# A change to a kernel

A Trainium2 kernel in raw Bass. Each change is traced through the code before it is run; then its result is given, and at the end why.

## The inputs

From the reference program:

~~~python
D_MODEL = 1024
BATCH = 1
SEQ = 512
DEPTH = 2
A_HEADS = 4
A_DK = 128
A_DV = 128
A_KD = A_HEADS * A_DK
A_WIDTH = A_HEADS * A_DV
A_CHUNK = 64
B_Q_HEADS = 8
B_KV_HEADS = 2
B_HEAD_DIM = 64
B_WIDTH = B_Q_HEADS * B_HEAD_DIM
B_KV_WIDTH = B_KV_HEADS * B_HEAD_DIM
WINDOW = 128
ROPE_DIM = B_HEAD_DIM // 4
ROPE_THETA = 500000.0
AB_IN_WIDTH = 2 * A_KD + 2 * A_WIDTH + B_WIDTH + 2 * B_KV_WIDTH
AB_OUT_WIDTH = A_WIDTH + B_WIDTH
POOL_WINDOWS = (2, 4, 8, 16)
POOL_GROUPS = 4
POOL_GROUP = D_MODEL // POOL_GROUPS
D_FF = 2816
CONV_WIDTH = 3
N_EVEN = (DEPTH + 1) // 2
N_ODD = DEPTH // 2
ALPHA = (2.0 * DEPTH) ** 0.25
BETA = (8.0 * DEPTH) ** -0.25
LN_EPS = 1e-5
RMS_EPS = 1e-6
F32 = jnp.float32
CTX_LEN = 256
GRID_W = 64
N_EVEN_2 = (DEPTH + 1) // 2
N_ODD_2 = DEPTH // 2
N_MOD = 6
EPS = 1e-6
MIX_WIDTH = D_MODEL
FOURIER_WIDTH = MIX_WIDTH // 2
FOURIER_GROUPS = 4
FOURIER_GROUP_DIM = FOURIER_WIDTH // FOURIER_GROUPS
GLA_HEADS = 4
GLA_DV = GLA_VAL_WIDTH // GLA_HEADS
def setup_inputs(seed=0):
    out = dict(first_inputs(seed))
    for name, value in second_inputs(seed + 1).items():
        if name != "x":
            out[name + "_2"] = value
    return out
def setup_inputs(seed=0):
    import zlib
    import numpy as np
    out = dict(_drawn_inputs(seed))
    spreads = {}
    factors = {'hgrn_norm_g': 8.0,
     'attn_sinks': 8.0,
     'pool_scale': 8.0,
     'ffn_conv_b': 8.0,
     'g_norm_mix_2': 3.739,
     'g_norm_ffn_2': 3.175,
     'g_norm_final_2': 2.723,
     'g_gla_out_2': 7.183,
     'g_q_2': 8.0,
     'g_k_2': 8.0,
     'b_ffn_conv_2': 3.739}
    for name, (base, spread) in spreads.items():
        noise = np.random.default_rng([zlib.crc32(name.encode()), seed]).standard_normal(out[name].shape)
        drawn = base * np.exp(spread * noise) if base else spread * noise
        out[name] = __import__('jax').numpy.asarray(drawn.astype(out[name].dtype))
    for name, factor in factors.items():
        out[name] = (out[name] * factor).astype(out[name].dtype)
    return out
~~~

## The kernel

This version passes the check below. Parts that the changes do not touch are left out, as marked.

~~~python
from contextlib import ExitStack
import itertools
import numpy as np
import concourse.bass as bass
from concourse import mybir
F32 = mybir.dt.float32
F32R = mybir.dt.float32r
I32 = mybir.dt.int32
U8 = mybir.dt.uint8
ALU = mybir.AluOpType
ACT = mybir.ActivationFunctionType
AX = mybir.AxisListType
P = 128
D = 1024
KD = D // P
# ... lines 16 to 21 stand in the diff
FG = FT // 2
NMOD = 6 * KD
JOB_RING, IN1_RING = 3, 2
# ... lines 25 to 27 left out
LN_EPS, RMS_EPS, EPS = 1e-5, 1e-6, 1e-6
NEG = -1.0e30
TWO_PI = 2.0 * np.pi
LATS = slice(CTX, TALL)
WIDE = 2
WINDOW = 16
GROUPS = 4
STRIP = 2 * P + WINDOW
HEAD_ORDER = [0, 2, 4, 6, 1, 3, 5, 7]
# ... lines 37 to 44 stand in the diff
        at += n
    return table, at
SMALL, SMALL_COLS = _small_table()
def _order():
    order, base = [], {}
    def run(label, name, first, n, kt=KD):
# ... lines 51 to 53 left out
        for half in range(2):
# ... lines 55 to 88 left out
def bank_release(g):
    before = g - 4 if in_four(g) else g - 2
    return (RELEASE[before],) if before >= 0 else ()
def segments(tokens):
    both = [(0, CTX, 0), (CTX, LAT, 1)]
    return both if tokens == TALL else both[1:]
class Signals:
# ... lines 96 to 103 left out
    def tick(self, name, key=None, step=1):
        sem = self.sem(name)
        self.count[name] += step
        assert (name, key) not in self.made, (name, key)
        self.made[name, key] = self.count[name]
        return sem, step
    def seen(self, name, key=None):
        return self.sem(name), self.table[name, key] if self.table else 1
class Place:
    def __init__(self, nc, at, tag=""):
        self.nc, self.at, self.tag = nc, at, tag
# ... lines 115 to 120 left out
class Kernel:
    def __init__(self, nc, ctx, ins, out, table):
        self.nc, self.ins, self.out = nc, ins, out
        signals = Signals(nc, ctx, table)
        self.tick, self.seen, self.made = signals.tick, signals.seen, signals.made
# ... lines 126 to 136 left out
        self.ones = sb("ones", [P, P])
# ... lines 138 to 146 left out
        self.rstd = sb("rstd", [P, TALL])
        tmps = Place(nc, sb.at)
        self.tmp = [sb(f"tmp{i}", [P, LAT]) for i in range(2)]
        self.ps = ctx.enter_context(nc.psum_tensor("ps", [P, 8, BANK], F32))
        at = sb.at
# ... lines 152 to 156 left out
        first = Place(nc, at)
# ... lines 158 to 203 left out
        self.gcombs = [ev(f"gcomb{i}", [P, 2 * TALL])[:, :] for i in (1, 2, 3)]
        self.v2 = self.gtop[:, :].rearrange("p (t c) -> p t c", c=4 * P)
        fo = Place(nc, self.h_lo_at + 4 * 4 * TALL)
# ... lines 207 to 219 stand in the diff
        self.aturn, self.ao = self.mean, an("ao", [P, 5, LAT])
    def col(self, name, i=0, n=1):
        at = SMALL[name][0] + i
        return self.small[:, at:at + n]
    def mod(self, block, layer, m, f, seg=1):
        at = slice(m * KD + f, m * KD + f + 1)
# ... lines 226 to 230 left out
def sp_fetch(k, g):
    if g >= len(ORDER):
        return
    name, n, kt = ORDER[g]
    s, sp = g % 2, k.nc.sync
    if g >= 2:
        sp.wait_ge(*k.seen("w_lo", g - 2))
    sp.dma_start(k.w_raw[s][:, 0:kt * P], k.ins[name][n, :, :]).then_inc(*k.tick(f"w_load{s}", g, 16))
def act_split(k, g):
    if g >= len(ORDER):
        return
    s, w, act = g % 2, ORDER[g][2] * P, k.nc.scalar
    act.wait_ge(*k.seen(f"w_load{s}", g))
    if g >= 2:
        act.wait_ge(*k.seen("product", g - 2))
    act.activation(k.w_hi[s][:, 0:w], k.w_raw[s][:, 0:w], ACT.Copy).then_inc(*k.tick("w_hi", g))
# ... lines 247 to 253 left out
def pe_product(k, g, tokens, hi, lo, ready=(), place=None, free=(), part=None):
    s, kt, pe = g % 2, ORDER[g][2], k.nc.tensor
    part = range(kt) if part is None else part
    if 0 in part:
        pe.wait_ge(*k.seen("w_lo", g))
        for key in free or bank_release(g):
            pe.wait_ge(*k.seen(*key))
# ... lines 261 to 272 left out
def pe_pair(k, g, tokens, hi, lo, ready, free=None, apart=False):
    pe = k.nc.tensor
    for step in range(KD + PAIR_LAG):
        for t, c in ((g, step), (g + 1, step - PAIR_LAG)):
            if not 0 <= c < KD:
                continue
            if c == 0:
                pe.wait_ge(*k.seen("w_lo", t))
                for key in bank_release(t):
                    pe.wait_ge(*k.seen(*key))
# ... lines 283 to 296 left out
def act_keep(k, g, dst, tokens):
    act, s = k.nc.scalar, g % 2
    act.wait_ge(*k.seen("product", g))
    for t0, tn, bank in segments(tokens):
        t0 -= TALL - tokens
        last = act.activation(dst[:, t0:t0 + tn], k.ps[:, 2 * s + bank, 0:tn], ACT.Copy)
    last.then_inc(*k.tick("kept", g))
# ... lines 304 to 306 left out
    for t0, tn, bank in segments(tokens):
        x = k.x[:, f, t0:t0 + tn]
        last = dve.scalar_tensor_tensor(x, k.ps[:, product_bank(g, bank), 0:tn], gates[bank], x, ALU.mult, ALU.add)
# ... lines 310 to 314 left out
        self.key = (block, layer, f)
# ... lines 316 to 318 left out
def _spread(jobs, weights):
    slots, total, done, n, before = [], sum(weights), 0, 0, 0
    work = sum(len(j.vectors) for j in jobs)
    for w in weights:
        before += w
        first = n
# ... lines 325 to 333 left out
    at = (2 * layer + half) * (2 * FG + KD) + (2 * FG if down else 0)
# ... lines 335 to 341 left out
def sp_job_fetch(k, jobs, n):
    if n >= len(jobs):
        return
    job, sp = jobs[n], k.nc.sync
    if jobs is not START and n >= job_ring(jobs):
        sp.wait_ge(*k.seen("mods", jobs[n - job_ring(jobs)].key))
# ... lines 348 to 351 left out
def dve_job(k, jobs, n):
    job, dve = jobs[n], k.nc.vector
    w = job_buffer(k, jobs, n)
    bias = k.col("ada_b" if job.block == 0 else "mod_b", job.layer * NMOD + job.f)
    column = lambda v: k.mod(job.block, job.layer, 0, job.f, max(v - 1, 0))
    dve.wait_ge(*k.seen(*job_load(jobs, n)))
    if len(job.vectors) == 2:
        if n >= 2:
            dve.wait_ge(*k.seen("mods", jobs[n - 2].key))
        dve.tensor_tensor_reduce(k.m_term[n % 2][:, :], w, k.c_act[:, 1, :], 1.0, bias, ALU.mult, ALU.add, column(1)
                                 ).then_inc(*k.tick("mods", (*job.key, "context")))
    last = job.vectors[-1]
# ... lines 364 to 366 left out
    dve.tensor_tensor_reduce(w, w, vector, 1.0, bias, ALU.mult, ALU.add, column(last)).then_inc(*k.tick("mods", job.key))
def sp_vectors(k):
    sp = k.nc.sync
    sp.wait_ge(*k.seen("mixed", ("h", 3)))
    sp.dma_start(k.x[:, :, 0:CTX], k.ins["ctx"]).then_inc(*k.tick("x_load0", "context", 16))
    sp.wait_ge(*k.seen("mods", IN1[-1].key))
    sp.wait_ge(*k.seen("wa_mixed", 2))
    sp.dma_start(k.c_act[:, :, :].rearrange("p v n -> p (v n)"), k.ins["c_rows"].to_broadcast([P, 3 * D])).then_inc(*k.tick("c_load", "all", 16))
# ... lines 375 to 377 left out
def sp_start(k):
    sp, ins = k.nc.sync, k.ins
    sp.dma_start(k.c_act[:, 0, :], ins["c_rows"][:, 0:D].to_broadcast([P, D])).then_inc(*k.tick("c_load", "first", 16))
    sp.dma_start(k.small[:, :], ins["small"]).then_inc(*k.tick("small", None, 16))
    for f in range(KD):
        sp_job_fetch(k, START, 2 * f)
        sp_job_fetch(k, START, 2 * f + 1)
        sp.dma_start(k.x[:, f, LATS], ins["x"][:, f, :]).then_inc(*k.tick(f"x_load{f}", None, 16))
        if f in (2, 3):
            sp_fetch(k, f - 2)
    sp.dma_start(k.mean[:, :].bitcast(I32), ins["positions"].to_broadcast([P, LAT])).then_inc(*k.tick("consts", "positions", 16))
    sp.dma_start(k.ident[:, :], ins["ident"]).then_inc(*k.tick("consts", None, 16))
    sp_fetch(k, 2)
def pool_start(k):
    k.nc.gpsimd.memset(k.ones[:, :], 1.0).then_inc(*k.tick("ones"))
def act_start(k):
    act = k.nc.scalar
    act.wait_ge(*k.seen("c_load", "first"))
    act.activation(k.c_act[:, 0, :], k.c_act[:, 0, :], ACT.Silu).then_inc(*k.tick("c_act", "first"))
    for f in range(KD):
# ... lines 398 to 401 left out
        act.wait_ge(*k.seen("mods", START[2 * f + 1].key))
        if f >= 2:
            act.wait_ge(*k.seen("h_lo", ("first", f - 2)))
        act.activation(h, k.x[:, f, LATS], ACT.Identity, scale=k.mod(0, 0, 1, f), bias=k.mod(0, 0, 0, f)).then_inc(*k.tick("first_value", f))
        act.wait_ge(*k.seen("first_value", f))
        act.activation(k.h_hi[:, f, LATS], h, ACT.Copy).then_inc(*k.tick("h_hi", ("first", f)))
    for f in range(KD):
        x = k.x[:, f, LATS]
        act.activation(x, x, ACT.Copy, scale=ALPHA).then_inc(*k.tick("x_scaled", ("first", f)))
def dve_start(k):
# ... lines 412 to 415 left out
        last = dve.tensor_scalar(scales, scales, 1.0, None, ALU.add)
    last.then_inc(*k.tick("biases"))
    dve.wait_ge(*k.seen("biases"))
    dve.wait_ge(*k.seen("c_act", "first"))
# ... lines 420 to 427 left out
def act_high(k, label, f, ts, value, seg=None, made="value"):
    key = (label, f) if seg is None else (label, f, seg)
    k.nc.scalar.wait_ge(*k.seen(made, key))
    k.nc.scalar.activation(k.h_hi[:, f, ts], value, ACT.Copy).then_inc(*k.tick("h_hi", key))
def dve_low(k, label, f, ts, value, seg=None):
    key = (label, f) if seg is None else (label, f, seg)
    k.nc.vector.wait_ge(*k.seen("h_hi", key))
    k.nc.vector.tensor_tensor(k.h_lo[:, f, ts], value, k.h_hi[:, f, ts].bitcast(F32), ALU.subtract
                              ).then_inc(*k.tick("h_lo", key))
def sp_in1(k):
    sp, g0 = k.nc.sync, BASE["in1"]
# ... lines 439 to 452 left out
    sp = k.nc.sync
# ... lines 454 to 488 left out
    pe.wait_ge(*k.seen("kept", in1_tile(17 + f)))
    pe.wait_ge(*(k.seen("roped", (3, "sin")) if f == 0 else k.seen("wa_dve", (0, 0)) if f < 3 else k.seen("turned_out", ("v1", f - 2))))
    for i in range(4):
        last = pe.matmul(k.ps[:, v1_bank(f), i * P:(i + 1) * P], k.z1[:, 17 + f, i * P:(i + 1) * P], k.ident[:, :],
                         is_transpose=True, start=True, stop=True)
# ... lines 494 to 563 left out
def dve_table(k, i):
    dve = k.nc.vector
    ang, turns, dst, quarter = k.mean[:, :], k.rstd[:, 0:LAT], k.tmp[i][:, :], (0.0, 0.25)[i]
# ... lines 567 to 570 left out
        dve.tensor_scalar(ang, ang, k.col("inv_freq"), None, ALU.mult).then_inc(*k.tick("angles", 1))
# ... lines 572 to 593 left out
    dve, half = k.nc.vector, 1 << level
# ... lines 595 to 603 left out
    act.activation(comb, comb, ACT.Exp, scale=scale).then_inc(*k.tick("decay", (label, i)))
def dve_decayed(k, label, i, comb, level, backward, q, kk):
    dve, half = k.nc.vector, 1 << level
# ... lines 607 to 610 left out
        last = dve.tensor_tensor(part(cc, side), part(cc, side), part(factor, side), ALU.mult)
# ... lines 612 to 619 left out
    half = 1 << level
# ... lines 621 to 626 left out
    at = wide * P + (i - wide) * directions * 2 * P
# ... lines 628 to 632 left out
    pool, src, at = k.nc.gpsimd, mask_stage(att, directions), 0
# ... lines 634 to 651 left out
def pe_scores(k, label, i, lhs, rhs, units, steps, some=(0, 1, 2)):
    pe, wide, groups = k.nc.tensor, is_wide(steps, i), score_groups(steps, i, len(units))
    before = i - 1 if i else None
    for g, (first, second, n) in enumerate(groups):
# ... lines 656 to 663 left out
        bank = score_bank(g)
# ... lines 665 to 678 left out
    for g, (first, second, n) in enumerate(score_groups(steps, i, n_units)):
# ... lines 680 to 682 left out
        bank = score_bank(g)
# ... lines 684 to 716 left out
        pe.wait_ge(*k.seen("kept", in1_tile(3)))
# ... lines 718 to 784 left out
        act.activation(f, kk, ACT.Ln, bias=1.0).then_inc(*k.tick("hg_gates", 1))
    elif step == 2:
        act.wait_ge(*k.seen("hg_gates", 1))
        act.activation(f, f, ACT.Exp, scale=-1.0).then_inc(*k.tick("hg_gates", 2))
# ... lines 789 to 792 left out
        act.wait_ge(*k.seen("kept", in1_tile(11)))
# ... lines 794 to 811 left out
    for h, at in enumerate(hg_heads()):
# ... lines 813 to 816 left out
    for h, at in enumerate(hg_heads()):
# ... lines 818 to 821 left out
    for h, at in enumerate(hg_heads()):
# ... lines 823 to 825 left out
    act.activation(b, b, ACT.Exp, scale=-0.5).then_inc(*k.tick("root", "h"))
def hg_heads():
    return [slice(h * LAT, (h + 1) * LAT) for h in range(4)]
def dve_hg_gates(k, step):
    dve = k.nc.vector
    _, f, _, _, kk, _, _ = hg_views(k)
    raw, e, prob, one_less = (k.hlb[:, i * 4:(i + 1) * 4] for i in range(4))
    if step == 0:
        dve.tensor_tensor(e, k.col("lb_raw", 0, 4), k.col("lb_raw", 0, 4), ALU.subtract).then_inc(*k.tick("hg_lb", 0))
        dve.wait_ge(*k.seen("kept", in1_tile(7)))
# ... lines 836 to 861 left out
        at = slice(h * LAT, (h + 1) * LAT)
        last = dve.tensor_tensor_scan(b[:, at], k.mean[:, :], f[:, at], 0.0, ALU.mult, ALU.add)
# ... lines 864 to 908 left out
    for h, at in enumerate(heads):
        dve.scalar_tensor_tensor(comb0[:, at], comb0[:, at], k.col("norm_g"), b[:, at], ALU.mult, ALU.mult).then_inc(*k.tick("normed", ("h", h)))
    for h, at in enumerate(heads):
# ... lines 912 to 916 left out
    sp = k.nc.sync
# ... lines 918 to 927 left out
    pe.wait_ge(*k.seen("kept", in1_tile(12 + j)))
# ... lines 929 to 931 left out
def dve_wa_rope(k, j):
    dve, x = k.nc.vector, wa_x(k, j)
    sin, cos = k.tmp[0][:, :], k.tmp[1][:, :]
# ... lines 935 to 937 left out
    dve.tensor_tensor(k.turned1, k.ps[:, 2 * (j % 2), :], sin, ALU.mult).then_inc(*k.tick("roped", (j, "sin")))
    dve.tensor_tensor(x, x, cos, ALU.mult).then_inc(*k.tick("roped", (j, "cos")))
    dve.wait_ge(*k.seen("roped", (j, "cos")))
    dve.tensor_tensor(x, x, k.turned1, ALU.add).then_inc(*k.tick("roped", (j, "sum")))
# ... lines 942 to 954 left out
    for half in range(2):
# ... lines 956 to 966 left out
    for half in range(2):
# ... lines 968 to 1007 left out
        last = pe.matmul(out, k.z1[rows, 12 + h // 2, n * P:(n + 1) * P],
                         k.kk[h // 4][rows, k0:k0 + nk], start=True, stop=True)
# ... lines 1010 to 1012 left out
    for half in range(2):
# ... lines 1014 to 1039 left out
    for h, at in enumerate(hg_heads()):
# ... lines 1041 to 1053 left out
        at = sn[:, i, 0:min(n + 1, 2) * P]
        last = act.activation(at, at, ACT.Exp, bias=k.wn[n % 2][:, i:i + 1], accum_out=k.wrs[n % 2][:, i:i + 1])
# ... lines 1056 to 1065 left out
    for h, at in enumerate(hg_heads()):
# ... lines 1067 to 1077 left out
        last = dve.scalar_tensor_tensor(sn[:, heads, :], got, 64 ** -0.5, mask.to_broadcast([P, heads.stop - heads.start, nk]), ALU.mult, ALU.add)
# ... lines 1079 to 1082 left out
    dve.tensor_tensor(m, m, k.col("sinks", 0, 8), ALU.max).then_inc(*k.tick("wa_dve", (n, 2)))
    dve.wait_ge(*k.seen("wa_dve", (n, 2)))
    dve.tensor_tensor(es, k.col("sinks", 0, 8), m, ALU.subtract)
# ... lines 1086 to 1101 left out
    return TALL if st in (("rms", 1), ("rms", 2)) else LAT
# ... lines 1103 to 1150 left out
    pe, last = k.nc.tensor, KD - 1
# ... lines 1152 to 1158 left out
    for out, at, bank in pieces:
# ... lines 1160 to 1166 left out
    for out, at, bank in pieces:
# ... lines 1168 to 1172 left out
    act.activation(r, total, ACT.Ln, scale=1.0 / width, bias=k.col(eps)).then_inc(*k.tick("root_log", label))
    act.wait_ge(*k.seen("root_log", label))
    act.activation(r, r, ACT.Exp, scale=-0.5).then_inc(*k.tick("root", label))
def sp_tiles(k, base, n):
    for i in range(n):
        sp_fetch(k, base + i + 3)
# ... lines 1179 to 1231 left out
    last = split is None
# ... lines 1233 to 1249 left out
    act_high(k, st, f, LATS, h, made="modulated")
def act_scaled(k, which, f):
    x = k.x[:, f, LATS]
    k.nc.scalar.activation(x, x, ACT.Identity, scale=k.coef[:, 2, 1, f:f + 1], bias=k.coef[:, 3, 1, f:f + 1]
                           ).then_inc(*k.tick("x_scaled", (which, f)))
def dve_coefficients1(k, layer, m, which, mods):
    dve = k.nc.vector
    scale, shift = (k.mods1[:, layer, i * KD:(i + 1) * KD] for i in (m + 1, m))
# ... lines 1258 to 1295 left out
    at = SMALL[name_w][0] + layer * parts * 3 * FT + half * FG + j
# ... lines 1297 to 1301 left out
    for half in range(2):
# ... lines 1303 to 1310 left out
    for half in range(2):
# ... lines 1312 to 1325 left out
    for half in range(2):
# ... lines 1327 to 1344 left out
def act_up(k, block, layer, half, tokens, n):
    act, f, g, j, part = k.nc.scalar, k.ffns[block, layer], BASE["up", block, layer, half] + n, n // 2, n % 2
    skip = TALL - tokens
    if part == 0 or block == 1:
        taps, bias = ffn_taps(k, block, layer, half, j, part)
# ... lines 1350 to 1352 left out
        for t0, tn, bank in segments(tokens):
# ... lines 1354 to 1367 left out
    for half in range(2):
# ... lines 1369 to 1395 left out
def dve_up(k, block, layer, half, tokens, n):
    dve, f, g, j, part = k.nc.vector, k.ffns[block, layer], BASE["up", block, layer, half] + n, n // 2, n % 2
    skip, key = TALL - tokens, (block, layer, half, j)
# ... lines 1399 to 1424 left out
    sp = k.nc.sync
# ... lines 1426 to 1448 left out
        at = slice(CTX + i * P, CTX + (i + 1) * P)
# ... lines 1450 to 1457 left out
def pe_pool_time(k, f):
    pe, g = k.nc.tensor, f // 2
    vh, vl = (v[g % 2][:, :, (f % 2) * P:(f % 2 + 1) * P] for v in (k.mixed_hi, k.mixed_lo))
    out, NT = k.ps[:, pooled_bank(f), :], LAT // P
# ... lines 1462 to 1697 left out
CONTEXT = slice(0, CTX)
# ... lines 1699 to 1993 left out
def act_gl_biased(k, d):
    act, loga = k.nc.scalar, gl_logs(k, d)
    act.wait_ge(*k.seen("gl_gates", d))
    for f in range(2):
        for t0, tn, bank in segments(TALL):
            last = act.activation(loga[:, f * TALL + t0:f * TALL + t0 + tn], k.ps[:, 4 + 2 * f + bank, 0:tn], ACT.Identity,
                                  bias=k.col("bgate", 2 * d + f))
# ... lines 2001 to 2088 left out
def pe_gl_values(k, h0, chunks):
# ... lines 2090 to 2092 left out
    elif 0 in chunks:
        pe.wait_ge(*k.seen("mixed_out", ("g", 1)))
# ... lines 2095 to 2111 left out
def pe_gl_sum(k, h):
    pe = k.nc.tensor
    pe.wait_ge(*k.seen("squared", ("g", h)))
    if h:
        pe.wait_ge(*k.seen("root_log", ("g", h - 1)))
    for t0, tn, bank in segments(TALL):
        last = pe.matmul(k.ps[:, 6 + bank, 0:tn], k.ones[:, :], gl_squares(k, h)[:, t0:t0 + tn], start=True, stop=True)
    last.then_inc(*k.tick("summed", ("g", h)))
# ... lines 2120 to 2142 left out
def act_gla(k):
    act = k.nc.scalar
    act_split(k, BASE["out2"] + 1)
    for h in range(4):
        act.wait_ge(*k.seen("mixed", ("g", h // 2 * 2)))
        act.activation(gl_head(k, h), gl_mixed(k, h), ACT.Copy).then_inc(*k.tick("mixed_out", ("g", h)))
        act.wait_ge(*k.seen("mixed_out", ("g", h)))
        if h >= 2:
            act.wait_ge(*k.seen("summed", ("g", h - 2)))
        else:
            act.wait_ge(*k.seen("state_add", ("g", 0, NC2 - 2)))
        act.activation(gl_squares(k, h), gl_head(k, h), ACT.Square).then_inc(*k.tick("squared", ("g", h)))
# ... lines 2155 to 2167 left out
def act_gl_root(k, h):
    act = k.nc.scalar
    act.wait_ge(*k.seen("summed", ("g", h)))
    if h:
        act.wait_ge(*k.seen("normed", ("g", h - 1)))
    for t0, tn, bank in segments(TALL):
        last = act.activation(gl_roots(k)[:, t0:t0 + tn], k.ps[:, 6 + bank, 0:tn], ACT.Ln, scale=1.0 / P, bias=k.col("eps6"))
    last.then_inc(*k.tick("root_log", ("g", h)))
    act.wait_ge(*k.seen("root_log", ("g", h)))
    act.activation(gl_roots(k), gl_roots(k), ACT.Exp, scale=-0.5).then_inc(*k.tick("root", ("g", h)))
def dve_gl_scaled(k):
    dve, q = k.nc.vector, gl_views(k)[0]
    dve.wait_ge(*k.seen("kept", BASE["in2"] + QK + 1))
    dve.tensor_scalar(q, q, 0.125, None, ALU.mult).then_inc(*k.tick("gl_q"))
def dve_gl_first(k):
    dve, (_, kk, (e0, e1), doubled, _) = k.nc.vector, gl_views(k)
    dve.wait_ge(*k.seen("kept", BASE["in2"] + QK + 3))
# ... lines 2185 to 2233 left out
def dve_gla(k):
# ... lines 2235 to 2244 left out
    for h in range(4):
        o = gl_head(k, h)
        dve.wait_ge(*k.seen("root", ("g", h)))
        dve.scalar_tensor_tensor(o, o, k.col("ggla", h), gl_roots(k), ALU.mult, ALU.mult).then_inc(*k.tick("normed", ("g", h)))
        dve.wait_ge(*k.seen("normed", ("g", h)))
# ... lines 2250 to 2254 left out
def dve_gl_states(k, d):
    dve, state = k.nc.vector, gl_views(k)[4]
    for n in range(NC2 - 1):
# ... lines 2258 to 2261 left out
        for f in range(2):
            new, add = state[:, d, f * NC2 + nxt, :], k.ps[:, bank, half * 256 + f * P:half * 256 + (f + 1) * P]
            if n:
                at = f * NC2 + c
                last = dve.scalar_tensor_tensor(new, state[:, d, at, :], k.gexp[:, d, at:at + 1], add, ALU.mult, ALU.add)
            else:
                last = dve.tensor_copy(new, add)
        last.then_inc(*k.tick("state", ("g", d, n + 1)))
# ... lines 2270 to 2277 stand in the diff
QUERY_BANK, SUM_BANK = 3, 1
def steps_of(p):
    return [4 * (p - 2) + t for t in range(NT)] if p >= 2 else []
def sp_attention(k):
    sp = k.nc.sync
# ... lines 2283 to 2291 stand in the diff
    pe_product(k, QKV + 2, TALL, k.h_hi, k.h_lo)
    pe_key_sums(k, 0)
# ... lines 2294 to 2307 stand in the diff
                pe_query(k, p, PARTS[t])
            if p == PERIODS - 1:
                pe_attout_part(k, 0, (range(2), range(2, 3), range(3, 4), range(4, 5))[t])
# ... lines 2311 to 2313 left out
            if s >= 2:
                pe_probs(k, s - 2)
            if t == 0 and p <= HEADS:
# ... lines 2317 to 2324 stand in the diff
    pe_attout_part(k, 1, range(2))
    pe_mix(k, HEADS - 1)
# ... lines 2327 to 2330 left out
def pe_query(k, p, part):
    if len(part):
        pe_product(k, QKV + 4 + p, LAT, k.h_hi, k.h_lo, (), QUERY_BANK, [("kept", QKV + (3 + p if p else 2))], part)
def pe_key_sums(k, j):
    pe = k.nc.tensor
    for i, (t0, tn, bank) in enumerate(segments(TALL)):
        pe.wait_ge(*k.seen("squared", ("k", j, i)))
# ... lines 2338 to 2348 stand in the diff
    if j:
        pe.wait_ge(*k.seen("v_lo", j - 1))
    for i in range(NS):
# ... lines 2352 to 2371 stand in the diff
        pe.wait_ge(*k.seen("q_lo", h))
# ... lines 2373 to 2379 stand in the diff
    for i in range(2):
        kh, kl = (a[:, h // 4, i * HALF:(i + 1) * HALF] for a in (k.k_hi, k.k_lo))
        for n, (x, y) in enumerate(((qh, kh), (qh, kl), (ql, kh))):
            last = pe.matmul(k.ps[:, bank + i, 0:HALF], x, y, start=n == 0, stop=n == 2)
    last.then_inc(*k.tick("at_scored", s))
def pe_probs(k, s):
    pe = k.nc.tensor
    pe.wait_ge(*k.seen("at_probs", s))
    for half in range(2):
        if s:
            pe.wait_ge(*k.seen("p_lo", (s - 1, half)))
        for i in range(3):
            j = 3 * half + i
            last = pe.matmul(k.ps[:, 2 * half, i * P:(i + 1) * P], k.probs[s % 4][:, j * P:(j + 1) * P], k.ident[:, :],
                             is_transpose=True, start=True, stop=True)
        last.then_inc(*k.tick("turn", ("p", s, half)))
def mix_bank(h):
    return SUM_BANK if h < HEADS - 1 else 0
def pe_mix(k, h):
# ... lines 2399 to 2405 stand in the diff
        vh, vl = (a[:, h // 4, j, :] for a in (k.v_hi, k.v_lo))
        for n, (x, y) in enumerate(((vh, k.p_hi), (vh, k.p_lo), (vl, k.p_hi))):
            last = pe.matmul(k.ps[:, mix_bank(h), :], x, y[:, j, :], start=j == 0 and n == 0, stop=j == NS - 1 and n == 2)
    last.then_inc(*k.tick("mixed", ("at", h)))
def act_attention(k):
# ... lines 2411 to 2413 left out
    act_keep(k, QKV + 1, k.k_raw[:, 1, :], TALL)
    act_split(k, QKV + 3)
    act_key_root(k, 0)
    act_key_squares(k, 1)
    act_keep(k, QKV + 2, k.v_raw[:, 0, :], TALL)
# ... lines 2419 to 2434 stand in the diff
                act_query(k, p)
            if t == 0 and s >= 2:
                act_probs(k, s - 2)
            if t == 1 and p <= HEADS:
# ... lines 2439 to 2458 left out
def act_key_squares(k, j):
    act = k.nc.scalar
    act.wait_ge(*k.seen("kept", QKV + j))
    for i, (t0, tn, bank) in enumerate(segments(TALL)):
        if j:
            act.wait_ge(*k.seen("summed", ("k", 0, i)))
        act.activation(k.tmp[i][:, 0:tn], k.k_raw[:, j, t0:t0 + tn], ACT.Square).then_inc(*k.tick("squared", ("k", j, i)))
def act_key_root(k, j):
    act = k.nc.scalar
    act.wait_ge(*k.seen("summed", ("k", j, 1)))
    if j:
        act.wait_ge(*k.seen("normed", ("k", 0)))
    for t0, tn, bank in segments(TALL):
        last = act.activation(k.rstd[:, t0:t0 + tn], k.ps[:, 6 + bank, 0:tn], ACT.Ln, scale=1.0 / P, bias=k.col("eps6"))
    last.then_inc(*k.tick("root_log", ("k", j)))
    act.wait_ge(*k.seen("root_log", ("k", j)))
# ... lines 2475 to 2481 stand in the diff
def act_values(k, j):
    act = k.nc.scalar
    act.wait_ge(*k.seen("turn", ("v", j)))
    act.activation(k.v_hi[:, j, :, :], values_bank(k), ACT.Copy).then_inc(*k.tick("v_hi", j))
def act_query(k, p):
# ... lines 2487 to 2490 left out
    act.activation(k.q_raw[p % 2], k.ps[:, QUERY_BANK, :], ACT.Copy).then_inc(*k.tick("kept", g))
    act.wait_ge(*k.seen("kept", g))
    if p < 2:
# ... lines 2494 to 2502 stand in the diff
    act = k.nc.scalar
    act.wait_ge(*k.seen("roped", ("q", p, "sum")))
# ... lines 2505 to 2517 stand in the diff
def act_probs(k, s):
    act = k.nc.scalar
# ... lines 2520 to 2527 left out
def act_mixed(k, h):
    act = k.nc.scalar
    act.wait_ge(*k.seen("mixed", ("at", h)))
    if h >= 5:
        act.wait_ge(*k.seen("h_lo", ("attn", h - 5)))
    act.activation(k.ao[:, head_place(h), :], k.ps[:, mix_bank(h), :], ACT.Copy).then_inc(*k.tick("mixed_out", ("attn", h)))
def act_head_high(k, h):
    if h == 0:
        k.nc.scalar.wait_ge(*k.seen("product", QKV + 11))
    act_high(k, "attn", h, LATS, k.ao[:, head_place(h), :], made="mixed_out")
def dve_attention(k):
# ... lines 2539 to 2564 stand in the diff
                dve_query_low(k, p - 1)
# ... lines 2566 to 2572 stand in the diff
                dve_head_low(k, h)
    dve_at_probs(k, 4 * HEADS - 1)
    for s in (4 * HEADS - 2, 4 * HEADS - 1):
        dve_probs_low(k, s)
# ... lines 2577 to 2590 stand in the diff
    dve.tensor_tensor(k.v_lo[:, j, :, :], values_bank(k), k.v_hi[:, j, :, :].bitcast(F32), ALU.subtract).then_inc(*k.tick("v_lo", j))
def dve_key_low(k, j):
    dve = k.nc.vector
    dve.wait_ge(*k.seen("k_hi", j))
    dve.tensor_tensor(k.k_lo[:, j, :], k.k_raw[:, j, :], k.k_hi[:, j, :].bitcast(F32), ALU.subtract).then_inc(*k.tick("k_lo", j))
def dve_query_low(k, p):
# ... lines 2597 to 2617 stand in the diff
    dve.reciprocal(k.ars[:, at], k.ars[:, at]).then_inc(*k.tick("at_inv", s))
    dve.wait_ge(*k.seen("at_inv", s))
    dve.tensor_scalar(k.probs[s % 4], k.probs[s % 4], k.ars[:, at], None, ALU.mult).then_inc(*k.tick("at_probs", s))
# ... lines 2621 to 2644 left out
def dve_final(k):
    dve = k.nc.vector
    dve.wait_ge(*k.seen("root", "final"))
    for f in range(KD):
        x = k.x[:, f, LATS]
        dve.scalar_tensor_tensor(x, x, k.col("gfin", f), k.rstd[:, LATS], ALU.mult, ALU.mult).then_inc(*k.tick("final", f))
# ... lines 2651 to 2680 left out
def pe_program(k):
    k.nc.tensor.wait_ge(*k.seen("ones"))
# ... lines 2683 to 2758 left out
def shape_constants():
# ... lines 2760 to 2776 left out
            rot1[head + 8 + i, 0, head + i] = -1.0
            rot1[head + i, 0, head + 8 + i] = 1.0
    for g in range(2):
# ... lines 2780 to 2789 stand in the diff
        inside = (to >= t) & (to - t < w)
        first = np.where(inside, 1.0 / np.minimum(to + 1.0, w), 0.0)[:, 0:P] - np.eye(P)
        later = np.where(inside, 1.0 / w, 0.0)
        strips.append(np.concatenate([first, later[:, 0:P] - np.eye(P), later[:, P:]], 1))
# ... lines 2794 to 2798 left out
    for name, n in (("dft_lat", LAT), ("dft_ctx", CTX)):
        cn, sn = dft(n)
        odd = sn[n // 2:0:-1]
        odd[0] = cn[n // 2]
        m = np.stack([cn[:n // 2], odd]) / np.sqrt(n * P)
        c[name] = np.ascontiguousarray(m.reshape(2, n // 2 // P, P, n).transpose(2, 0, 1, 3).astype(np.float32))
# ... lines 2805 to 2812 stand in the diff
    c["inv_freq"] = np.concatenate([per, per]).reshape(P, 1)
    return c
def tiles(w, pad=None):
    rows, cols = w.shape
    return w.reshape(rows // P, P, cols // P, P).transpose(2, 1, 0, 3).reshape(cols // P, P, (rows // P) * P)
def columns(a):
    return np.moveaxis(a.reshape(*a.shape[:-1], a.shape[-1] // P, P), -1, 0).reshape(P, -1)
def layout(inputs):
# ... lines 2821 to 2826 left out
    parts = {
        "ada_b": columns(g["ada_b"]), "mod_b": columns(g["b_mod_2"]), "ln_g": columns(g["ln_g"]), "ln_b": columns(g["ln_b"]),
        "lb_raw": columns(g["hgrn_lb_raw"]), "norm_g": columns(g["hgrn_norm_g"]), "pool_scale": columns(g["pool_scale"]),
# ... lines 2830 to 2838 stand in the diff
    for name, w in (("ada_w", g["ada_w"]), ("w_mod", g["w_mod_2"])):
        a[name] = w.transpose(0, 2, 1).reshape(2 * NMOD, P, D)
    a["c_rows"] = np.concatenate([g["c"][0], g["c_ctx_2"], g["c_2"][0]]).reshape(1, 3 * D)
# ... lines 2842 to 2858 left out
def kernel(**inputs):
# ... lines 2860 to 2863 left out
    for _ in range(2):
        nc = bacc.Bacc("TRN2", target_bir_lowering=False, num_devices=1)
        ins = {n: nc.dram_tensor(f"in_{n}", v.shape, mybir.dt.from_np(v.dtype), kind="ExternalInput").ap()
# ... lines 2867 to 2871 left out
~~~

## The check

Each version is built for the chip and then run in the instruction-level simulator with its race detector on. The run must end, and the outputs must be finite and agree with the reference within bounds. A version can fail by a data race, a semaphore race, a deadlock, NaN or inf, wrong values, a read of memory that it has not written, or a refusal by the build. The simulator fills memory that was never written with NaN and refuses most reads of bytes that still belong to an earlier tile. The race detector takes semaphore waits and drains, with what follows from them, as order. Queue order serves between TensorE's matmuls and transposes, except in the row-tile case below; on another engine it does not order a compute instruction's write after an earlier compute instruction's read, whatever the distance. It also counts as data races, when nothing orders them, two engines on one PSUM bank and 32-partition quadrant, reads included; two matmuls from different row tiles of one tiling mode into one bank and quadrant; and two Pool instructions in which different Q7 cores both read or both write the same 16 partitions, the cores being counted from each operand's start partition. A wait on an engine's compute instruction covers its earlier compute instructions. Most reads of SBUF or PSUM bytes last written under another tensor's name are refused, padding included.

## Change 1, to the kernel above

~~~diff
--- before.py
+++ after.py
@@ -16,6 +16,7 @@
 CTX, LAT = 256, 512
 TALL = CTX + LAT
 CHUNK = 128
+NT = LAT // P
 LEVELS = 7
 F_FF = 2816
 FT = F_FF // P
@@ -37,8 +38,8 @@
 def _small_table():
     sizes = [("ada_b", 96), ("mod_b", 96), ("ln_g", 32), ("ln_b", 32),
              ("lb_raw", 4), ("norm_g", 1), ("pool_scale", 8), ("fcw", 2 * 3 * FT), ("fcb", 2 * FT),
-             ("gmix", 16), ("gffn", 16), ("gfin", 8), ("bgate", 4), ("ggla", 4), ("gq", 1), ("gk", 1),
-             ("cw2", 2 * 3 * 2 * FT), ("cb2", 2 * 2 * FT), ("inv_freq", 1), ("sinks", 8), ("eps5", 1), ("eps6", 1)]
+             ("gmix", 16), ("gffn", 16), ("gfin", 8), ("bgate", 4), ("ggla", 4), ("gq", 1), ("gk", 1), ("gq_other", 1), ("gk_other", 1),
+             ("cw2", 2 * 3 * 2 * FT), ("cb2", 2 * 2 * FT), ("inv_freq", 1), ("sinks", 8), ("eps5", 1), ("eps6", 1), ("eps_sum", 1)]
     table, at = {}, 0
     for name, n in sizes:
         table[name] = (at, n)
@@ -207,13 +208,15 @@
         self.feat = fo("dft_f", [P, 2 * P])
         self.dlat, self.dctx = fo("dft_lat", [P, 2, LAT // P // 2, LAT]), fo("dft_ctx", [P, 2, CTX // P // 2, CTX])
         an = Place(nc, at)
-        self.acos, self.asin, self.arot = an("acos", [P, LAT]), an("asin", [P, LAT]), an("arot", [P, P])
+        self.acos, self.asin = an("acos", [P, LAT]), an("asin", [P, LAT])
+        self.qr = an("qr", [P, 2, NT])
         self.q_raw = [an(f"q_raw{i}", [P, LAT])[:, :] for i in range(2)]
         self.q_hi, self.q_lo = ([an(f"q_{n}{i}", [P, LAT], F32R) for i in range(2)] for n in ("hi", "lo"))
         self.k_hi, self.k_lo = (an(f"k_{n}", [P, 2, TALL], F32R) for n in ("hi", "lo"))
         self.v_hi, self.v_lo = (an(f"v_{n}", [P, 2, TALL // P, P], F32R) for n in ("hi", "lo"))
         raw = Place(nc, an.at)
         self.k_raw, self.v_raw = raw("k_raw", [P, 2, TALL]), raw("v_raw", [P, 2, TALL])
+        self.k_turn = raw("k_turn", [P, 2, LAT])
         self.p_hi, self.p_lo = (an(f"p_{n}", [P, TALL // P, LAT], F32R) for n in ("hi", "lo"))
         self.probs = [an(f"probs2_{i}", [P, TALL])[:, :] for i in range(4)]
         self.anm, self.ars = an("anm", [P, 4]), an("ars", [P, 4])
@@ -2270,8 +2273,8 @@
 def pe_out2(k):
     ready = [("h_lo", ("fourier", c)) for c in range(4)] + [("h_lo", ("gla", c)) for c in range(4, KD)]
     pe_residual(k, BASE["out2"], TALL, k.h_hi, k.h_lo, ready, ("rms", 1), paired=True)
-NS, NT, HEADS = TALL // P, LAT // P, 8
-HALF = TALL // 2
+NS, HEADS = TALL // P, 8
+HALF, HALF_P = TALL // 2, P // 2
 QKV = BASE["qkv"]
 PERIODS = HEADS + 2
 PARTS = [range(0, 3), range(3, 5), range(0), range(5, 8)]
@@ -2283,9 +2286,28 @@
     sp.wait_ge(*k.seen("taken", QKV - 1))
     sp.dma_start(k.acos[:, :], k.ins["cos2"]).then_inc(*k.tick("load", "cos2", 16))
     sp.dma_start(k.asin[:, :], k.ins["sin2"]).then_inc(*k.tick("load", "sin2", 16))
-    sp.dma_start(k.arot[:, :], k.ins["rot2"]).then_inc(*k.tick("load", "rot2", 16))
-    sp_tiles(k, QKV, 12)
+    for i in range(12):
+        sp_fetch(k, QKV + i + 3)
+        if i == 1:
+            for j in range(2):
+                sp_swap_key(k, j)
+        if 4 <= i:
+            sp_swap_query(k, i - 4)
     sp_tiles(k, BASE["attout"], KD)
+def sp_swap_key(k, j):
+    sp = k.nc.sync
+    sp.wait_ge(*k.seen("kept", QKV + j))
+    for half in range(2):
+        to, of = (slice(HALF_P * h, HALF_P * (h + 1)) for h in (half, 1 - half))
+        sp.dma_start(k.k_turn[to, j, :], k.k_raw[of, j, LATS]).then_inc(*k.tick(f"swap_key{j}", half, 16))
+def sp_swap_query(k, p):
+    sp = k.nc.sync
+    sp.wait_ge(*k.seen("kept", QKV + 4 + p))
+    if p:
+        sp.wait_ge(*k.seen("roped", ("q", p - 1, "sum")))
+    for half in range(2):
+        to, of = (slice(HALF_P * h, HALF_P * (h + 1)) for h in (half, 1 - half))
+        sp.dma_start(k.aturn[to, :], k.q_raw[p % 2][of, :]).then_inc(*k.tick("swap", (p, half), 16))
 def pe_attention(k):
     pe = k.nc.tensor
     pe_pair(k, QKV, TALL, k.h_hi, k.h_lo, rms_parts(2), apart=True)
@@ -2294,14 +2316,10 @@
     pe_product(k, QKV + 3, TALL, k.h_hi, k.h_lo)
     pe_key_sums(k, 1)
     pe_values(k, 0)
-    pe.wait_ge(*k.seen("load", "rot2"))
     pe_query(k, 0, range(KD))
-    pe_key_turn(k, 0)
     pe_values(k, 1)
     pe_query_sum(k, 0)
     pe_query(k, 1, range(KD))
-    pe_key_turn(k, 1)
-    pe_query_turn(k, 0)
     for p in range(2, PERIODS):
         for t, s in enumerate(steps_of(p)):
             if p < HEADS and t != 1:
@@ -2317,8 +2335,6 @@
                 pe_query_sum(k, p - 1)
             if t == 1 and p < HEADS:
                 pe_query(k, p, PARTS[t])
-            if t == 1 and p <= HEADS:
-                pe_query_turn(k, p - 1)
     pe_probs(k, 4 * HEADS - 2)
     pe_attout_part(k, 0, range(5, 6))
     pe_probs(k, 4 * HEADS - 1)
@@ -2338,11 +2354,6 @@
         if j:
             pe.wait_ge(*k.seen("root_log", ("k", j - 1)))
         pe.matmul(k.ps[:, 6 + bank, 0:tn], k.ones[:, :], k.tmp[i][:, 0:tn], start=True, stop=True).then_inc(*k.tick("summed", ("k", j, i)))
-def pe_key_turn(k, j):
-    pe = k.nc.tensor
-    pe.wait_ge(*k.seen("normed", ("k", j)))
-    pe.wait_ge(*k.seen("root_log", ("k", 1)))
-    pe.matmul(k.ps[:, 6 + j, :], k.arot[:, :], k.k_raw[:, j, LATS], start=True, stop=True).then_inc(*k.tick("rotated", ("k", j)))
 def pe_values(k, j):
     pe = k.nc.tensor
     pe.wait_ge(*k.seen("kept", QKV + 2 + j))
@@ -2352,20 +2363,20 @@
         last = pe.matmul(k.ps[:, 4 + i // 4, (i % 4) * P:(i % 4 + 1) * P], k.v_raw[:, j, i * P:(i + 1) * P], k.ident[:, :],
                          is_transpose=True, start=True, stop=True)
     last.then_inc(*k.tick("turn", ("v", j)))
+def query_sums(k):
+    return k.ps[:, SUM_BANK, 0:NT]
 def pe_query_sum(k, p):
     pe = k.nc.tensor
     pe.wait_ge(*k.seen("squared", ("q", p)))
     if p == 0:
         pe.wait_ge(*k.seen("kept", QKV + 3))
     elif p < 3:
-        pe.wait_ge(*k.seen("roped", ("q", p - 1, "sin")))
+        pe.wait_ge(*k.seen("root_log", ("q", p - 1)))
     else:
         pe.wait_ge(*k.seen("mixed_out", ("attn", p - 3)))
-    pe.matmul(k.ps[:, SUM_BANK, :], k.ones[:, :], k.tmp[p % 2][:, :], start=True, stop=True).then_inc(*k.tick("summed", ("q", p)))
-def pe_query_turn(k, p):
-    pe = k.nc.tensor
-    pe.wait_ge(*k.seen("normed", ("q", p)))
-    pe.matmul(k.ps[:, SUM_BANK, :], k.arot[:, :], k.q_raw[p % 2], start=True, stop=True).then_inc(*k.tick("rotated", ("q", p)))
+    for t in range(NT):
+        last = pe.matmul(query_sums(k)[:, t:t + 1], k.tmp[p % 2][:, t * P:(t + 1) * P], k.ones[:, 0:1], start=True, stop=True)
+    last.then_inc(*k.tick("summed", ("q", p)))
 def pe_score(k, s):
     pe, h, t, bank = k.nc.tensor, s // 4, s % 4, 4 + 2 * (s % 2)
     if t == 0:
@@ -2373,7 +2384,7 @@
     if s % 16 == 0:
         pe.wait_ge(*k.seen("k_lo", s // 16))
     if s < 2:
-        pe.wait_ge(*k.seen(*(("v_lo", 1) if s == 0 else ("roped", ("k", 1, "sin")))))
+        pe.wait_ge(*k.seen(*(("v_lo", 1) if s == 0 else ("root_log", ("k", 1)))))
     else:
         pe.wait_ge(*k.seen("at_exp", s - 2))
     qh, ql = (q[h % 2][:, t * P:(t + 1) * P] for q in (k.q_hi, k.q_lo))
@@ -2399,7 +2410,7 @@
     pe = k.nc.tensor
     pe.wait_ge(*k.seen("p_lo", (4 * h + 3, 1)))
     if h < HEADS - 2:
-        pe.wait_ge(*k.seen("roped", ("q", h + 2, "sin")))
+        pe.wait_ge(*k.seen("root_log", ("q", h + 2)))
     elif h < HEADS - 1:
         pe.wait_ge(*k.seen("mixed_out", ("attn", h - 1)))
     for j in range(NS):
@@ -2419,16 +2430,16 @@
     act_split(k, QKV + 4)
     act_keep(k, QKV + 3, k.v_raw[:, 1, :], TALL)
     act_split(k, QKV + 5)
+    act_values(k, 0)
+    act_key_high(k, 0)
     act_key_root(k, 1)
-    act_values(k, 0)
     act_query(k, 0)
-    act_key_high(k, 0)
     act_values(k, 1)
+    act_split(k, QKV + 6)
+    act_query_high(k, 0)
     act_query_root(k, 0)
-    act_split(k, QKV + 6)
     act_query(k, 1)
     act_key_high(k, 1)
-    act_query_high(k, 0)
     for p in range(2, PERIODS):
         for t, s in enumerate(steps_of(p)):
             if t == 3 and p < HEADS:
@@ -2475,7 +2486,7 @@
     act.activation(k.rstd[:, :], k.rstd[:, :], ACT.Exp, scale=-0.5).then_inc(*k.tick("root", ("k", j)))
 def act_key_high(k, j):
     act = k.nc.scalar
-    act.wait_ge(*k.seen("roped", ("k", j, "sum")))
+    act.wait_ge(*k.seen("normed", ("k", j)))
     act.activation(k.k_hi[:, j, :], k.k_raw[:, j, :], ACT.Copy).then_inc(*k.tick("k_hi", j))
 def values_bank(k):
     return k.ps[:, 4:6, :].rearrange("p b (i t) -> p (b i) t", t=P)[:, 0:NS, :]
@@ -2494,9 +2505,9 @@
         act.wait_ge(*k.seen("summed", ("k", 1, 1)))
     act.activation(k.tmp[p % 2][:, :], k.q_raw[p % 2], ACT.Square).then_inc(*k.tick("squared", ("q", p)))
 def act_query_root(k, p):
-    act, r = k.nc.scalar, k.tmp[p % 2][:, :]
+    act, r = k.nc.scalar, k.qr[:, p % 2, :]
     act.wait_ge(*k.seen("summed", ("q", p)))
-    act.activation(r, k.ps[:, SUM_BANK, :], ACT.Ln, scale=1.0 / P, bias=k.col("eps6")).then_inc(*k.tick("root_log", ("q", p)))
+    act.activation(r, query_sums(k), ACT.Ln, bias=k.col("eps_sum")).then_inc(*k.tick("root_log", ("q", p)))
     act.wait_ge(*k.seen("root_log", ("q", p)))
     act.activation(r, r, ACT.Exp, scale=-0.5).then_inc(*k.tick("root", ("q", p)))
 def act_query_high(k, p):
@@ -2505,13 +2516,16 @@
     if p >= 2:
         act.wait_ge(*k.seen("at_scored", 4 * (p - 2) + 3))
     act.activation(k.q_hi[p % 2][:, :], k.q_raw[p % 2], ACT.Copy).then_inc(*k.tick("q_hi", p))
+def query_root(k, s):
+    return k.qr[:, s // 4 % 2, s % 4:s % 4 + 1]
 def act_at_exp(k, s):
     act, bank, at = k.nc.scalar, 4 + 2 * (s % 2), slice(s % 4, s % 4 + 1)
     act.wait_ge(*k.seen("at_max", (s, 1)))
+    act.wait_ge(*k.seen("root", ("q", s // 4)))
     if s >= 4:
         act.wait_ge(*k.seen("turn", ("p", s - 4, 1)))
     act.activation(k.probs[s % 4].rearrange("p (i k) -> p i k", i=2), k.ps[:, bank:bank + 2, 0:HALF], ACT.Exp,
-                   scale=P ** -0.5, bias=k.anm[:, at], accum_out=k.ars[:, at]).then_inc(*k.tick("at_exp", s))
+                   scale=query_root(k, s), bias=k.anm[:, at], accum_out=k.ars[:, at]).then_inc(*k.tick("at_exp", s))
 def turned_probs(k, s, half):
     place = lambda part: part[:, 3 * half:3 * half + 3, (s % 4) * P:(s % 4 + 1) * P]
     return k.ps[:, 2 * half, 0:HALF].rearrange("p (j t) -> p j t", t=P), place
@@ -2539,26 +2553,24 @@
     dve = k.nc.vector
     dve_split(k, QKV + 2)
     dve_split(k, QKV + 3)
+    dve.wait_ge(*k.seen("load", "cos2"))
+    dve.wait_ge(*k.seen("load", "sin2"))
+    dve_key_rope(k, 0)
+    dve_key_rope(k, 1)
     dve_key_normed(k, 0)
     dve_split(k, QKV + 4)
-    dve_key_normed(k, 1)
     dve_split(k, QKV + 5)
     dve_values_low(k, 0)
-    dve.wait_ge(*k.seen("load", "rot2"))
-    dve_rope(k, ("k", 0), k.k_raw[:, 0, LATS], 6)
+    dve_key_low(k, 0)
+    dve_key_normed(k, 1)
     dve_values_low(k, 1)
-    dve_key_low(k, 0)
-    dve_query_normed(k, 0)
+    dve_query_rope(k, 0)
     dve_split(k, QKV + 6)
-    dve_rope(k, ("k", 1), k.k_raw[:, 1, LATS], 7, ("k", 0))
-    dve_rope(k, ("q", 0), k.q_raw[0], SUM_BANK, ("k", 1))
+    dve_query_low(k, 0)
     dve_key_low(k, 1)
-    dve_query_low(k, 0)
     for p in range(2, PERIODS):
         for t, s in enumerate(steps_of(p)):
             dve_at_max(k, s)
-            if t == 1 and p <= HEADS:
-                dve_query_normed(k, p - 1)
             if s:
                 dve_at_probs(k, s - 1)
             if t == 2 and p <= HEADS:
@@ -2566,7 +2578,7 @@
             if s >= 2:
                 dve_probs_low(k, s - 2)
             if t == 1 and p <= HEADS:
-                dve_rope(k, ("q", p - 1), k.q_raw[(p - 1) % 2], SUM_BANK, ("q", p - 2))
+                dve_query_rope(k, p - 1)
             if t == 0 and p < HEADS:
                 dve_split(k, QKV + 4 + p + 1)
             for h in LOW_PARTS.get((p, t), ()):
@@ -2577,14 +2589,17 @@
     dve_head_low(k, HEADS - 2)
     dve_split(k, BASE["attout"] + 1)
     dve_head_low(k, HEADS - 1)
+def dve_key_rope(k, j):
+    dve_rope(k, ("k", j), k.k_raw[:, j, LATS], k.k_turn[:, j, :], "gk")
 def dve_key_normed(k, j):
-    dve, x = k.nc.vector, k.k_raw[:, j, :]
+    dve, x, y = k.nc.vector, k.k_raw[:, j, CONTEXT], k.k_raw[:, j, LATS]
     dve.wait_ge(*k.seen("root", ("k", j)))
-    dve.scalar_tensor_tensor(x, x, k.col("gk"), k.rstd[:, :], ALU.mult, ALU.mult).then_inc(*k.tick("normed", ("k", j)))
-def dve_query_normed(k, p):
-    dve, x = k.nc.vector, k.q_raw[p % 2]
-    dve.wait_ge(*k.seen("root", ("q", p)))
-    dve.scalar_tensor_tensor(x, x, k.col("gq"), k.tmp[p % 2][:, :], ALU.mult, ALU.mult).then_inc(*k.tick("normed", ("q", p)))
+    dve.wait_ge(*k.seen("squared", ("k", j, 0)))
+    dve.scalar_tensor_tensor(x, x, k.col("gk"), k.rstd[:, CONTEXT], ALU.mult, ALU.mult)
+    dve.wait_ge(*k.seen("roped", ("k", j, "sum")))
+    dve.tensor_tensor(y, y, k.rstd[:, LATS], ALU.mult).then_inc(*k.tick("normed", ("k", j)))
+def dve_query_rope(k, p):
+    dve_rope(k, ("q", p), k.q_raw[p % 2], k.aturn[:, :], "gq")
 def dve_values_low(k, j):
     dve = k.nc.vector
     dve.wait_ge(*k.seen("v_hi", j))
@@ -2597,21 +2612,22 @@
     dve = k.nc.vector
     dve.wait_ge(*k.seen("q_hi", p))
     dve.tensor_tensor(k.q_lo[p % 2][:, :], k.q_raw[p % 2], k.q_hi[p % 2][:, :].bitcast(F32), ALU.subtract).then_inc(*k.tick("q_lo", p))
-def dve_rope(k, key, x, bank, before=None):
+def dve_rope(k, key, x, other, gain):
     dve = k.nc.vector
-    if before is not None:
-        dve.wait_ge(*k.seen("roped", (*before, "sum")))
-    dve.wait_ge(*k.seen("rotated", key))
-    dve.tensor_tensor(k.aturn[:, :], k.ps[:, bank, :], k.asin[:, :], ALU.mult).then_inc(*k.tick("roped", (*key, "sin")))
-    dve.tensor_tensor(x, x, k.acos[:, :], ALU.mult).then_inc(*k.tick("roped", (*key, "cos")))
+    dve.wait_ge(*(k.seen("swap", (key[1], 1)) if key[0] == "q" else k.seen(f"swap_key{key[1]}", 1)))
+    dve.scalar_tensor_tensor(other, other, k.col(gain + "_other"), k.asin[:, :], ALU.mult, ALU.mult).then_inc(*k.tick("roped", (*key, "sin")))
+    dve.wait_ge(*k.seen("squared", key if key[0] == "q" else (*key, 1)))
+    dve.scalar_tensor_tensor(x, x, k.col(gain), k.acos[:, :], ALU.mult, ALU.mult).then_inc(*k.tick("roped", (*key, "cos")))
+    dve.wait_ge(*k.seen("roped", (*key, "sin")))
     dve.wait_ge(*k.seen("roped", (*key, "cos")))
-    dve.tensor_tensor(x, x, k.aturn[:, :], ALU.add).then_inc(*k.tick("roped", (*key, "sum")))
+    dve.tensor_tensor(x, x, other, ALU.add).then_inc(*k.tick("roped", (*key, "sum")))
 def dve_at_max(k, s):
     dve, bank, at = k.nc.vector, 4 + 2 * (s % 2), slice(s % 4, s % 4 + 1)
     dve.wait_ge(*k.seen("at_scored", s))
     dve.tensor_reduce(k.anm[:, at], k.ps[:, bank:bank + 2, 0:HALF], AX.XY, ALU.max).then_inc(*k.tick("at_max", (s, 0)))
     dve.wait_ge(*k.seen("at_max", (s, 0)))
-    dve.tensor_scalar(k.anm[:, at], k.anm[:, at], -(P ** -0.5), None, ALU.mult).then_inc(*k.tick("at_max", (s, 1)))
+    dve.wait_ge(*k.seen("root", ("q", s // 4)))
+    dve.tensor_scalar(k.anm[:, at], k.anm[:, at], query_root(k, s), -1.0, ALU.mult, ALU.mult).then_inc(*k.tick("at_max", (s, 1)))
 def dve_at_probs(k, s):
     dve, at = k.nc.vector, slice(s % 4, s % 4 + 1)
     dve.wait_ge(*k.seen("at_exp", s))
@@ -2780,10 +2796,6 @@
         for i in range(64):
             rot1[g * 64 + i, 1 + g, i] = rot1[g * 64 + i, 1 + g, 64 + i] = 1.0
     c["rot1"] = rot1
-    rot2 = np.zeros((P, P), np.float32)
-    for i in range(64):
-        rot2[64 + i, i], rot2[i, 64 + i] = -1.0, 1.0
-    c["rot2"] = rot2
     t, to = np.meshgrid(np.arange(P), np.arange(P + WINDOW), indexing="ij")
     strips = []
     for w in (2, 4, 8, 16):
@@ -2805,8 +2817,8 @@
     inv = (10000.0 ** (-np.arange(0, 64, 2, dtype=np.float32) / 64)).astype(np.float32)
     r, col = np.meshgrid(np.arange(LAT // 64), np.arange(64), indexing="ij")
     ang = np.concatenate([r.reshape(-1, 1).astype(np.float32) * inv, col.reshape(-1, 1).astype(np.float32) * inv], -1)
-    for name, fn in (("cos2", np.cos), ("sin2", np.sin)):
-        c[name] = np.ascontiguousarray(np.concatenate([fn(ang), fn(ang)], 1).T.astype(np.float32))
+    for name, first, fn in (("cos2", 1.0, np.cos), ("sin2", -1.0, np.sin)):
+        c[name] = np.ascontiguousarray(np.concatenate([first * fn(ang), fn(ang)], 1).T.astype(np.float32))
     inv1 = (500000.0 ** (-np.arange(0, 16, 2, dtype=np.float32) / 16)).astype(np.float32)
     per = np.zeros(64, np.float32)
     per[0:8] = per[8:16] = inv1
@@ -2830,9 +2842,11 @@
         "fcw": columns(g["ffn_conv_w"]), "fcb": columns(g["ffn_conv_b"]), "gmix": columns(g["g_norm_mix_2"]),
         "gffn": columns(g["g_norm_ffn_2"]), "gfin": columns(g["g_norm_final_2"]), "bgate": columns(g["b_gla_gate_2"]),
         "ggla": columns(g["g_gla_out_2"]), "gq": columns(g["g_q_2"]), "gk": columns(g["g_k_2"]),
+        "gq_other": np.roll(columns(g["g_q_2"]), P // 2, 0), "gk_other": np.roll(columns(g["g_k_2"]), P // 2, 0),
         "cw2": columns(g["w_ffn_conv_2"].reshape(2, 3, 2, F_FF).transpose(0, 2, 1, 3)),
         "cb2": columns(g["b_ffn_conv_2"]), "inv_freq": c["inv_freq"],
         "eps5": np.full((P, 1), LN_EPS, np.float32), "eps6": np.full((P, 1), EPS, np.float32),
+        "eps_sum": np.full((P, 1), P * EPS, np.float32),
         "sinks": np.broadcast_to(g["attn_sinks"][:, HEAD_ORDER], (P, 8)),
     }
     a["small"] = np.concatenate([parts[n] for n in SMALL], 1)
~~~

### Trace

1. The diff, in order.
- `NT` moves to the top of the file and is still 512 // 128 = 4.
- `small` gains `gq_other`, `gk_other` and `eps_sum`, one column each.
- `arot` goes, `qr` [P, 2, 4] arrives, and `k_turn` [P, 2, 512] is placed after `k_raw` and `v_raw`.
- SP drops the `rot2` load and gains `sp_swap_key` (semaphores `swap_key0`, `swap_key1`) and `sp_swap_query` (semaphore `swap`).
- PE loses the rotation matmuls; the query sum becomes four one-column matmuls into bank 1.
- ACT reorders its prologue; the query root goes to `qr`; the exponent takes `scale=query_root`.
- DVE ropes before normalising, and the maximum is scaled by `query_root`.
- On the host, the sign moves into `sin2`, and two rolled gains are added.

2. Space and overlay. `arot` frees 128 words per partition and `qr` takes 8. `k_raw` and `v_raw` fill 2 * 1536 = 3072 words, exactly `p_hi` (6 * 512). `k_turn` therefore covers the first 1024 words of `p_lo`. It is written by the swap DMAs under its own name, then read by the rope. The first `p_lo` write comes after scores, which need `k_lo`, which follows `normed` and hence the last read of `k_turn`. This closes.

3. Arithmetic. With `lhsT = tmp[:, t*P:(t+1)*P]` and `rhs = ones[:, 0:1]`, output partition r of column t is the sum of squares of token tP + r. Scores use `q[:, t*P:(t+1)*P]` as stationary, so their partitions are the same tokens. Ln(sum + P*EPS) followed by Exp at -0.5 gives rsqrt(mean + EPS) / sqrt(P), so the old `P ** -0.5` is included. The root is positive, so max(score) * root * -1 is the right bias. Four `start=True` matmuls share bank 1; by the Trainium skill's PSUM page only bits are cleared, not data, and nothing accumulates across columns.

4. Rope values. The swap puts rows 64–127 into 0–63 and the reverse. `sin2` is negative in its first half, and the gain of the other half is the roll by 64. The result is g*x*cos + g_other*x_other*sin with the same signs as the deleted `rot2`. The values agree.

5. Deadlock through SP? At i = 1, SP fetches QKV+4 (needs `w_lo` of QKV+2, DVE's first split), then waits `kept` QKV and QKV+1, neither of which needs the key rope. At i = 4, fetch QKV+7 needs `w_lo` QKV+5, and swap 0 needs `kept` QKV+4; DVE splits QKV+4 and QKV+5 before `dve_query_rope(k, 0)`. At i = 6, fetch QKV+9 needs `w_lo` QKV+7, split at p = 2, t = 0; swap 2 needs query 2, kept at t = 3. At i = 11, fetch QKV+14 needs the p = 7 split of QKV+12, and swap 7 needs query 7, kept in p = 7; its rope is at p = 8. No cycle appears.

6. Prologue across ACT, DVE and PE. `act_key_high(k, 0)` waits `normed` 0, which waits root 0 and the rope. `act_key_root(k, 1)` waits `normed` 0 before rewriting `rstd`. `act_values(k, 1)` follows `act_query(k, 0)`, matching PE's order. `act_split(k, QKV + 6)` precedes `act_query_high(k, 0)`, and DVE ropes query 0 before splitting QKV+6. The order is consistent.

7. In-place hazards. Could the rope overwrite keys that ACT is still squaring? `dve_rope` waits `squared` for latents, and `dve_key_normed` waits `squared` (k, j, 0) for context. The DMA reads of `k_raw` and `q_raw` finish before the overwrite, because both halves are counted by the swap wait. `aturn` is rewritten only after `roped` (q, p-1, sum).

8. Can different increments meet the swap waits? For queries, the wait is on 32p + 32, which needs both halves of 16; the next pair is not issued until the previous rope has ended. For keys, each j has its own semaphore and the wait is on 32, the total. No partial mix meets either.

9. Reuse of `qr`. At period 3, `act_query_root(k, 2)` rewrites slot 0, which `act_at_exp(k, 3)` read on the same engine. ACT's queue order does not settle a write after a read. The printed chain, `summed` (q, 2) and PE's `at_exp` wait in `pe_score(k, 4)`, reaches only step 2. A `p_hi` wait in DVE's `dve_probs_low(k, 1)` might reach step 3 if `act_probs(k, 1)` follows that exponent. The lines after `if t == 1 and p <= HEADS:` on ACT and the body of `act_probs` are left out, so this stays undecided.

10. The table loads. SP issues back to back:
`sp.dma_start(k.acos...).then_inc(*k.tick("load", "cos2", 16))`
`sp.dma_start(k.asin...).then_inc(*k.tick("load", "sin2", 16))`
With L the count before, the marks are L+16 and L+32. No wait stands between the two. The old code waited on `rot2`, at L+48, the total of everything in flight. DVE now executes
`dve.wait_ge(*k.seen("load", "cos2"))`
`dve.wait_ge(*k.seen("load", "sin2"))`
so its first wait is for L+16, while the two loads together add 32 increments.

11. Is L+16 tied to the cosine load by something else? Both are issued from SP, but the Trainium skill's DMA page says completion is not FIFO per issuing engine, and that two in-flight DMAs sharing a semaphore can fill each other's count. By that statement alone the sine load, or a mix of both, could meet the `cos2` wait. DVE's earlier `dve_split` of QKV+2 and QKV+3 depends on weight loads with semaphores `w_load0` and `w_load1`.

12. Does the second wait repair it? L+32 needs both loads, so the data read by `dve_key_rope` are complete: no stale tables and no data race on them. The first wait itself remains ambiguous, which the check counts as a semaphore race. `consts` also carries two loads, but its waits are left out, so it does not show that such a wait is accepted.

13. Weighing. The intermediate `load` wait is visible in printed lines and met before the attention steps, ahead of the undecided `qr` reuse. Arithmetic, space and wait cycles close. The forecast is a semaphore race at DVE's `cos2` wait, with some doubt over how strictly a wait followed by a full one is judged.

Verdict before the run: it fails with a semaphore race (chance of passing: 27 in 100).

### Result

The version passed the check. It also gave the right result on a Trainium2 chip.

## Why change 1 passed

A near version failed with a data race:

~~~text
PsumBankConflict: PSUM bank conflict (core 0): PE WRITE(ps) and the earlier Activation READ(ps) both use PSUM bank 2, partitions 0-31, and nothing orders them: the earlier instruction is Activation instruction #1036 and engine PE is only synchronized with Activation instructions through #1035.
Prior Instruction I-17084 : ACT Activation wait:S[summed]>=34 out=[dt.float32@qr_163_set+4:[[8, 128], [1, 4]]] in=[dt.float32@ps_set+1412:[[4096, 128], [1, 4]], dt.float32@small_65_set+860:[[861, 128], [1, 1]], 1, 0] func=ActivationFunctionType.Ln  update:S[root_log]++1
[cut]
~~~

From that version to this one:

~~~diff
--- before.py
+++ after.py
@@ -2279,5 +2279,5 @@
 PERIODS = HEADS + 2
 PARTS = [range(0, 3), range(3, 5), range(0), range(5, 8)]
-QUERY_BANK, MIX_BANK, SUM_BANK = 3, 1, 2
+QUERY_BANK, SUM_BANK = 3, 1
 def steps_of(p):
     return [4 * (p - 2) + t for t in range(NT)] if p >= 2 else []
@@ -2364,6 +2364,6 @@
                          is_transpose=True, start=True, stop=True)
     last.then_inc(*k.tick("turn", ("v", j)))
-def query_sums(k, p):
-    return k.ps[:, SUM_BANK, HALF + NT * (p % 2):HALF + NT * (p % 2 + 1)]
+def query_sums(k):
+    return k.ps[:, SUM_BANK, 0:NT]
 def pe_query_sum(k, p):
     pe = k.nc.tensor
@@ -2371,8 +2371,10 @@
     if p == 0:
         pe.wait_ge(*k.seen("kept", QKV + 3))
-    elif p >= 2:
-        pe.wait_ge(*k.seen("root_log", ("q", p - 2)))
+    elif p < 3:
+        pe.wait_ge(*k.seen("root_log", ("q", p - 1)))
+    else:
+        pe.wait_ge(*k.seen("mixed_out", ("attn", p - 3)))
     for t in range(NT):
-        last = pe.matmul(query_sums(k, p)[:, t:t + 1], k.tmp[p % 2][:, t * P:(t + 1) * P], k.ones[:, 0:1], start=True, stop=True)
+        last = pe.matmul(query_sums(k)[:, t:t + 1], k.tmp[p % 2][:, t * P:(t + 1) * P], k.ones[:, 0:1], start=True, stop=True)
     last.then_inc(*k.tick("summed", ("q", p)))
 def pe_score(k, s):
@@ -2404,10 +2406,10 @@
         last.then_inc(*k.tick("turn", ("p", s, half)))
 def mix_bank(h):
-    return MIX_BANK if h < HEADS - 1 else 0
+    return SUM_BANK if h < HEADS - 1 else 0
 def pe_mix(k, h):
     pe = k.nc.tensor
     pe.wait_ge(*k.seen("p_lo", (4 * h + 3, 1)))
-    if h == 0:
-        pe.wait_ge(*k.seen("kept", QKV + 2))
+    if h < HEADS - 2:
+        pe.wait_ge(*k.seen("root_log", ("q", h + 2)))
     elif h < HEADS - 1:
         pe.wait_ge(*k.seen("mixed_out", ("attn", h - 1)))
@@ -2506,5 +2508,5 @@
     act, r = k.nc.scalar, k.qr[:, p % 2, :]
     act.wait_ge(*k.seen("summed", ("q", p)))
-    act.activation(r, query_sums(k, p), ACT.Ln, bias=k.col("eps_sum")).then_inc(*k.tick("root_log", ("q", p)))
+    act.activation(r, query_sums(k), ACT.Ln, bias=k.col("eps_sum")).then_inc(*k.tick("root_log", ("q", p)))
     act.wait_ge(*k.seen("root_log", ("q", p)))
     act.activation(r, r, ACT.Exp, scale=-0.5).then_inc(*k.tick("root", ("q", p)))
~~~

The easiest place to break is the PSUM bank that holds the query sums, because PE writes it and ACT reads it. The near version put the sums in bank 2, at columns from `HALF`. The ACT read at `ps_set+1412` is 2*512 + 388, that is `HALF + NT`, so the query is an odd one. `pe_probs` writes columns 0 to 383 of bank 2 (`2 * half` with half 1). Disjoint columns do not help: the message and the Trainium skill's PSUM page both go by bank and quadrant. PE was synchronised only through ACT #1035, one short of the Ln. The PE instruction is cut off; it is likely a `pe_probs` transpose, whose only printed waits are `at_probs` and `p_lo`.

The passing version uses bank 1, which only the sums and the mix use in this loop's printed lines. Its order is a chain. `pe_mix(h)` waits `root_log` of query h + 2 for h < 6, so the Ln has read before the mix writes. `pe_query_sum(p)` waits `root_log` of p - 1 for p = 1 and 2, and `mixed_out` of p - 3 from p = 3, so ACT has copied the mix before the next sum writes. `pe_mix(6)` waits `mixed_out` of head 5, and head 7 goes to bank 0.

The trace in hindsight. The facts in step 10 hold: the two loads share a semaphore, and no wait stands between them. Steps 12 and 13 went wrong. They took `dve.wait_ge(*k.seen("load", "cos2"))` as a semaphore race on the ground that mixed increments could meet it. The next line, the `sin2` wait, asks for both loads, and the first table read comes after it in `dve_key_rope`. Step 12 saw that no stale data could follow, yet assumed that the checker would still refuse the first wait; nothing printed said so. The DMA page's hazard is data consumed on a count that was filled early, and here nothing is consumed between the two waits. That concerns the data. The semaphore rule goes by order: an increment that a wait did not count races only when it is ordered neither after the wait nor after the increments that the wait counted. The run shows that the pair was accepted.

No step visited the sharing of bank 1. Step 3 considered only the `start=True` bits, although `mix_bank` returns `SUM_BANK` and the changed waits on `root_log` were printed. Step 9 left `qr` reuse undecided; the run reported no race there.

To carry over. When small sums move into a PSUM bank that another matmul also writes, follow the waits both ways by bank and quadrant, not by column. When two DMA loads share a semaphore, check whether the increments that the partial wait does not count are ordered after it or after those it counts, and whether anything is read between the partial wait and the full one.
